# A change to a kernel

A Trainium2 kernel in raw Bass. Each change is traced through the code before it is run; then its result is given, and at the end why.

## The inputs

From the reference program:

~~~python
D_MODEL = 2048
BATCH = 1
SEQ = 256
DEPTH = 1
DEC_BATCH = 1
DEC_SEQ = 64
PAST_LEN = 256
CHUNK = 64
M_HEADS = 8
M_DK = 128
M_DV = 128
F_BIAS = 3.0
A_HEADS = 8
A_KV = 2
A_DH = 128
I_HEADS = 8
I_DH = 64
TOPK_MAX = 256
Q_BLOCK = 128
N_MEM = 256
C_HEADS = 4
C_DH = 256
N_BRANCH = 3
BRANCH_W = 1024
D_FF = 5632
CONV_W = 3
ROPE_THETA = 500000.0
ROPE_FRAC = 4
EPS = 1e-6
NEG = -1e30
IN_SPLITS = (M_HEADS * M_DK, M_HEADS * M_DK, M_HEADS * M_DV, M_HEADS * M_DV, M_HEADS, M_HEADS,
             A_HEADS * A_DH, A_KV * A_DH, A_KV * A_DH, I_HEADS * I_DH, I_DH, I_HEADS,
             C_HEADS * C_DH, N_BRANCH * D_MODEL)
IN_WIDTH = sum(IN_SPLITS)
kernel_name = "hybrid_mlstm_dsa_memxattn_convffn_step"
_drawn_inputs = setup_inputs
def setup_inputs(seed: int = 0) -> dict:
    key = jax.random.key(seed)
    ks = jax.random.split(key, 28)
    f32 = jnp.float32
    def nrm(k, shape, scale=1.0):
        return jax.random.normal(k, shape, f32) * scale
    F2 = 2 * D_FF
    return {
        "x_prompt": nrm(ks[0], (BATCH, SEQ, D_MODEL)),
        "x_sample": nrm(ks[1], (DEC_BATCH, DEC_SEQ, D_MODEL)),
        "mem_prompt": nrm(ks[2], (BATCH, N_MEM, D_MODEL)),
        "cache_dsa_k": nrm(ks[3], (DEPTH, DEC_BATCH, PAST_LEN, A_KV, A_DH)),
        "cache_dsa_v": nrm(ks[4], (DEPTH, DEC_BATCH, PAST_LEN, A_KV, A_DH)),
        "cache_dsa_kidx": nrm(ks[5], (DEPTH, DEC_BATCH, PAST_LEN, I_DH)),
        "state_mlstm_C": nrm(ks[6], (DEPTH, DEC_BATCH, M_HEADS, M_DV, M_DK), M_DK ** -0.5),
        "state_mlstm_n": nrm(ks[7], (DEPTH, DEC_BATCH, M_HEADS, M_DK), M_DK ** -0.5),
        "state_mlstm_m": nrm(ks[8], (DEPTH, DEC_BATCH, M_HEADS)),
        "state_ffn_conv": nrm(ks[9], (DEPTH, DEC_BATCH, CONV_W - 1, F2)),
        "cache_mem_k": nrm(ks[10], (DEPTH, DEC_BATCH, N_MEM, C_HEADS, C_DH)),
        "cache_mem_v": nrm(ks[11], (DEPTH, DEC_BATCH, N_MEM, C_HEADS, C_DH)),
        "g_mix": 1.0 + nrm(ks[12], (DEPTH, D_MODEL), 0.05),
        "w_in": nrm(ks[13], (DEPTH, D_MODEL, IN_WIDTH), D_MODEL ** -0.5),
        "b_igate": nrm(ks[14], (DEPTH, M_HEADS), 0.1),
        "b_fgate": F_BIAS + nrm(ks[15], (DEPTH, M_HEADS), 0.5),
        "w_branch": nrm(ks[16], (DEPTH, N_BRANCH, BRANCH_W, D_MODEL), BRANCH_W ** -0.5),
        "w_out": nrm(ks[17], (DEPTH, D_MODEL, D_MODEL), D_MODEL ** -0.5),
        "g_mem": 1.0 + nrm(ks[18], (DEPTH, D_MODEL), 0.05),
        "w_mem_kv": nrm(ks[19], (DEPTH, D_MODEL, 2 * C_HEADS * C_DH), D_MODEL ** -0.5),
        "g_ffn": 1.0 + nrm(ks[20], (DEPTH, D_MODEL), 0.05),
        "w_up": nrm(ks[21], (DEPTH, D_MODEL, F2), D_MODEL ** -0.5),
        "conv_w": nrm(ks[22], (DEPTH, CONV_W, F2), CONV_W ** -0.5),
        "conv_b": nrm(ks[23], (DEPTH, F2), 0.02),
        "w_down": nrm(ks[24], (DEPTH, D_FF, D_MODEL), D_FF ** -0.5),
        "g_final": 1.0 + nrm(ks[25], (D_MODEL,), 0.05),
    }
def setup_inputs(seed=0):
    import zlib
    import numpy as np
    out = dict(_drawn_inputs(seed))
    spreads = {}
    factors = {'conv_b': 4.487}
    for name, (base, spread) in spreads.items():
        noise = np.random.default_rng([zlib.crc32(name.encode()), seed]).standard_normal(out[name].shape)
        drawn = base * np.exp(spread * noise) if base else spread * noise
        out[name] = __import__('jax').numpy.asarray(drawn.astype(out[name].dtype))
    for name, factor in factors.items():
        out[name] = (out[name] * factor).astype(out[name].dtype)
    return out
~~~

## The kernel

This version passes the check below. Parts that the changes do not touch are left out, as marked.

~~~python
from contextlib import ExitStack, contextmanager
import numpy as np
import concourse.bass as bass
from concourse import mybir
F32 = mybir.dt.float32
F32R = mybir.dt.float32r
ACT = mybir.ActivationFunctionType
ALU = mybir.AluOpType
AX = mybir.AxisListType
ds = bass.ds
P = 128
D = 2048
TP, TS = 256, 64
T = TP + TS
PAST = 256
SS = PAST + TS
CH = 64
NCH = T // CH
KT = D // P
# ... lines 20 to 52 left out
X_ROWS = (P, P, TS)
KEYS = P + TP
Y_BATCHES = ((0, 0), (0, 1), (1, 0), (1, 1), (2, 0), (2, 1), (0, 2), (0, 3), (1, 2), (1, 3))
# ... lines 56 to 69 left out
C_COS128, C_SIN128, C_COS64, C_SIN64 = (384 + n * T for n in range(4))
# ... lines 71 to 98 left out
        self.eng, self.sem, self.n, self.base = eng, sem, 0, 0
# ... lines 100 to 112 left out
class Place:
# ... lines 114 to 121 left out
    def through(self, j):
        return self.lap * RING + (self.u + j + 1 + RING)
    def split(self, j):
        return self.lap * RING + (self.u + j + 1)
    def bank(self, t):
        return (self.t + t) % 2
    def bank_free(self, t):
        return self.pair + ((self.t + t) // 2 + 1)
    def bank_read(self, t):
# ... lines 131 to 134 left out
def layer(nc, a, o):
    with ExitStack() as ctx:
# ... lines 137 to 139 left out
        R_XN = R_RING + 3 * RING * UK * P * 4
        R_BC = R_XN + 2 * KT * T * 4
        R_BA = R_BC + 2 * 8 * T * 4
        R_BB = R_BA + 2 * 8 * T * 4
        R_K = R_BB + 2 * 8 * T * 4
        R_S = R_K + CW * 4
        R_W = R_S + 4224
        def at(name, off, shape, dt=F32):
            size = int(np.prod(shape)) * 4
            assert off + size <= END, name
            return nc.alloc_sbuf_tensor_at(name, [P] + shape, dt, offset=BASE + off)
# ... lines 151 to 197 left out
        cq_all = wc("c_q_features", [2, 2, T + CH])
# ... lines 199 to 204 left out
        kTs = wb("kT_sample", [2, SS])
        vnp = wb("v_prompt", [2, 256])
        vns = wb("v_new", [256])
        cvB = wb("cache_v", [2, 256])
        iw = wb("index_weights", [3, IH])
        acol = wb("ig_minus_b_cols", [3, MH])
        msk = wb("mask_bias", [KEYS + SS])
        rb = Region(R_BB, R_K)
        iqT = rb("index_qT", [4, T])
        ki2 = rb("index_kT", [T])
        kic = rb("index_kT_cache", [PAST])
        c_p = at("c_probs", rb.off, [3, NMEM])
        rlp = rb("relu_prompt", [2, KEYS])
        c_pT = at("c_probsT", rb.off, [2, T])
        rls = rb("relu_sample", [2, SS])
        xr = rb("gate_rows", [2, XW])
        ra = Region(R_BA, R_BB)
        vraw = ra("vT_raw", [2, T])
        ifw = ra("if_iw_raw", [T])
# ... lines 224 to 228 left out
        a_all = wa("a_features", [2, 4, T + CH])
# ... lines 230 to 241 left out
        qs = wp("q_sample", [2, 2, TS])
# ... lines 243 to 247 left out
        wt = Region(R_W + 2 * 4 * 4 * (T + CH), R_W + 2 * 4 * 4 * (T + CH) + 4 * (2 * KEYS + 3 * P))
        pTp = wt("probsT_prompt", [2, KEYS])
        pTs = wt("probsT_sample", [3 * P])
        wg = Region(R_W, WE)
        mghi = wg("merged_hi", [KT, T], F32R)
        mglo = wg("merged_lo", [KT, T], F32R)
        kg = Region(R_K + C_COS128 * 4, R_S)
        th = kg("gate_tanh", [3, T])
# ... lines 256 to 263 stand in the diff
        E2 = T + 4
        ext = wf("u_ext", [2, E2])
        cbuf = wf("conv", [2, E2])
        gth = wf("ffn_tanh", [E2])
        ybuf = wf("y", [T])
        fnv = wf("ffn_norm_var", [3, T])
        hg = at("h_scaled", R_BA, [KT, TP])
        hgs = at("h_scaled_sample", R_BA + KT * TP * 4, [KT, TS])
        ytok = at("y_tokens", R_XN, [3, D])
        gates = nc.dram_tensor("gate_scratch", (MH, 2, XW), F32, kind="Internal").ap()
        psum = [ctx.enter_context(nc.psum_tensor(f"bank{n}", [P, 512], F32)) for n in range(8)]
        G, M = psum[0:2], psum[2:8]
        y_banks = M[0:5] + G
        K_BANKS = ((M[4], M[5]), (M[2], M[3]), (M[0],), (M[4], M[5]))
        def sem(name):
            return ctx.enter_context(nc.semaphore(name))
        tables_in, cache_in, gains_in, ident_in, rows_in = (sem(n) for n in ("tables_in", "cache_in", "gains_in", "identity_in",
                                                                             "rows_in"))
        mem_in, x_in = [sem(f"mem_in{n}") for n in range(4)], [sem(f"x_in{n}") for n in range(4)]
        mem_first, raw_first, hi_first, lo_first = (sem(n + "_first") for n in ("mem", "raw", "w_hi", "w_lo"))
        raw_in = [sem(f"raw_in{n}") for n in range(RING)]
        w_hi, w_lo, w_used = sem("w_hi"), sem("w_lo"), sem("w_used")
        bank_read = [sem("bank_read0"), sem("bank_read1")]
        act_own, dve_own = sem("act_own"), sem("dve_own")
        sp_passed, pool_passed, dve_passed = (sem(n) for n in ("sp_passed", "pool_passed", "dve_passed"))
        mm_hi, mm_lo = (sem("mem_" + n) for n in ("hi", "lo"))
        t_ones, t_zero, t_sq, t_red, t_sum, t_tot, t_inv, t_dg, t_row, x_red, x_sum, p_own = (
            sem(n) for n in ("sqrt_ones", "zeros", "squares", "mem_square_parts", "mem_square_sums", "totals", "inverse_rms", "inverse_diagonal", "inverse_rows",
                             "x_square_parts", "x_square_sums", "pool_own"))
        sums, variances, roots = sem("sums"), sem("variances"), sem("roots")
        n_x, n_hi, n_lo = sem("norm_x"), sem("norm_hi"), sem("norm_lo")
        c_pad, a_pad = sem("c_q_padding"), sem("a_padding")
        t_minv = sem("mem_inverse_row_read")
        hT_in, hT_rest = sem("hT_in"), sem("hT_rest")
        c_kf, c_ck, c_cv, c_mvn, c_ko, c_vo = (sem("c_" + n) for n in (
            "k_features", "cache_k", "cache_v", "v_tokens", "k_out", "v_out"))
        c_sc, c_nm, c_exp, c_pn, c_pt, c_pTa, c_pTd, c_pv, c_hi, c_lo = (sem("c_" + n) for n in (
            "scores", "negmax", "exp", "probs", "transposes", "pT_act", "pT_dve", "values", "hi", "lo"))
        b_vx, b_gx, b_v, b_if, b_iw, b_sw, b_rp, b_kio, b_vo = (
            sem("b_" + n) for n in ("v_transposed", "gates_transposed", "v_tokens", "if_rows",
                                    "index_w", "swapped", "roped", "k_out", "v_out"))
        i_lg, i_relu, i_acc = (sem("i_" + n) for n in ("logits", "relu", "score"))
        g_0, g_f8, g_l, g_a, g_X, g_xo, g_mo = (sem("g_" + n) for n in ("zeros", "f_rows", "ln", "ig_minus_b", "rows",
                                                                         "rows_out", "m_out"))
        a_dm, a_De, a_s0, a_vn, a_sd, a_tok, a_s1, a_dn, a_hn, a_hT, a_co, a_cn, a_ga, a_hi, a_lo, a_out = (
            sem("a_" + n) for n in ("masked", "decays", "scores", "v_tokens", "decayed", "values", "states", "denominators",
                                    "h_tokens", "h_turned", "C_prompt", "C_sample", "gated", "hi", "lo", "C_out"))
        g_e = sem("g_exp_minus_m")
        a_de, a_cs = ([sem(f"a_{n}{e}") for e in range(2)] for n in ("rows_in", "state_in"))
        r_own, q_sw, q_rope, q_sc, q_nm, q_exp, q_pn, q_pt, q_pT, q_pv, q_hi, q_lo = (
            sem("q_" + n) for n in ("rotating", "swapped", "roped", "scores", "negmax", "exp", "probs",
                                    "transposes", "pT", "values", "hi", "lo"))
# ... lines 316 to 322 stand in the diff
        def v_units(w, slot):
# ... lines 324 to 331 stand in the diff
            else:
                eng.dma_start(o["y_sample"], ytok[:, 2, 0:D // 2]).then_inc(y_out, 16)
        def kv_stored(eng):
            eng.wait_ge(c_ko, 16 * CHD)
            eng.wait_ge(c_vo, 16 * CHD)
        block = ctx.enter_context(nc.Block())
        @block.sync
        def _(sp):
            sp.dma_start(gcols[:, :, :].rearrange("p g k -> p (g k)"), a["gain_cols"]).then_inc(gains_in, 16)
            def mem_half(n, done):
                sp.dma_start(memT[:, 2 * n:2 * n + 2, :].rearrange("p k t -> p (k t)"),
                             a["memT"][:, n * 2 * NMEM:(n + 1) * 2 * NMEM]).then_inc(done, 16)
            def mem_chunk(n):
                sp.dma_start(memT[:, 4 * n:4 * n + 4, :].rearrange("p k t -> p (k t)"),
# ... lines 346 to 349 left out
            def columns():
                sp.dma_start(ccols[:, :, :].rearrange("p j f -> p (j f)"), a["conv_cols"]).then_inc(rows_in, 16)
                sp.dma_start(mcol[0:MH, :], a["m_state_col"]).then_inc(rows_in, 16)
                sp.dma_start(gbias[0:MH, :], a["if_bias"]).then_inc(rows_in, 16)
            def identity():
                sp.dma_start(K[:, 0:C_FIRST], a["tables"][:, 0:C_FIRST]).then_inc(ident_in, 16)
            def tables():
                sp.dma_start(K[:, C_FIRST:CW], a["tables"][:, C_FIRST:CW]).then_inc(tables_in, 16)
            def load(pl, j, src, n=UK):
                sp.wait_ge(w_lo, pl.free(j))
                sp.sem_inc(sp_passed, 1)
                sp.dma_start(raw[:, pl.slot(j), 0:n, :].rearrange("p k c -> p (k c)"), src).then_inc(raw_in[pl.slot(j)], 16)
# ... lines 362 to 366 left out
            sp.dma_start(first[:, 0:4, :].rearrange("p k c -> p (k c)"), a["w_mem"][0][:, 0:4 * P]).then_inc(raw_first, 16)
# ... lines 368 to 404 left out
            for g in range(GROUPS):
# ... lines 406 to 414 left out
                with sp.Fori(1, KT // 2) as i:
# ... lines 416 to 420 left out
            for n in (0, 1, 2, 4):
                y_store(sp, n)
            kv_stored(sp)
            sp.wait_ge(b_vo, 32)
            sp.wait_ge(b_kio, 48)
# ... lines 426 to 432 stand in the diff
            pe.sem_inc(c_pv, 2)
            def multiply(pl, t, units, n, m=P, parts=None, each=None, c0=0, between=None):
                b = pl.bank(t)
                pe.wait_ge(bank_read[b], pl.bank_free(t))
                out = G[b][0:m, c0:n]
                for un, (j, hi, lo, k0, nk) in enumerate(units):
# ... lines 439 to 442 left out
                    pe.wait_ge(w_lo, pl.through(j))
# ... lines 444 to 451 left out
                    last.then_inc(w_used, 1)
            def tile_x(pl, t, j, each=None, c0=0):
                multiply(pl, t, [(j, xhi, xlo, 0, UK), (j + 1, xhi, xlo, UK, UK)], T, each=each, c0=c0)
            def k_unit(pl, head, j, un):
                h, l = v_units(whi, pl.slot(j)), v_units(wlo, pl.slot(j))
                for k in range(4):
                    k_ = 4 * un + k
                    if j == 0 and k == 2:
                        pe.wait_ge(w_lo, pl.through(0))
# ... lines 461 to 474 left out
                last.then_inc(w_used, 1)
            def v_unit(pl, j, un):
# ... lines 477 to 484 left out
                last.then_inc(w_used, 1)
            def turn(out, in_):
                return pe.transpose(out, in_, ident[0:in_.shape[0], 0:in_.shape[0]])
            def mm(out, lhsT, rhs, first=True, last=True):
                return pe.matmul(out, lhsT, rhs, start=first, stop=last)
# ... lines 490 to 495 left out
            def inverse_rows(n, width):
                pe.wait_ge(t_dg, n + 1)
                mm(M[n][:, 0:width], K[:, C_ONE:C_ONE + P], diag[:, 0:width]).then_inc(t_row, 1)
            def c_scores(h):
                pe.wait_ge(c_kf, CHD)
                pe.wait_ge(c_ck, h * 16 + 16)
                for n in (T_CQ + 2 * h, T_CQ + 2 * h + 1):
                    pe.wait_ge(bank_read[plc.bank(n)], plc.bank_read(n))
# ... lines 504 to 536 left out
            for j, (kind, h, un) in enumerate(KV_UNITS):
# ... lines 538 to 545 left out
                if kind == "v" and un == 0:
                    for m in range(2):
                        pe.wait_ge(bank_read[m], plc.bank_free(2 * h + m))
# ... lines 549 to 552 left out
                pe.wait_ge(*((w_lo, plc.through(j)) if j else (lo_first, 1)))
# ... lines 554 to 562 left out
            for t in range(9):
# ... lines 564 to 566 left out
                if t == 4:
                    pe.wait_ge(c_lo, 2 * CHD + 2)
                    pe.wait_ge(cache_in, 64)
# ... lines 570 to 574 left out
                if t == 5:
                    pe.wait_ge(g_a, 1)
                    for u in range(3):
                        n = P if u < 2 else TS
# ... lines 579 to 581 left out
                if t >= 5:
                    n = t - 5
                    pe.wait_ge(b_rp, n + 2)
                    if n:
                        pe.wait_ge(i_relu, 4 * n)
                    for e in range(2):
                        q = 64 * e
                        mm(M[3 + e][:, 0:P], iqT[q:q + 64, n, 0:P], ki2[q:q + 64, 0:P])
                        mm(M[3 + e][:, P:KEYS], iqT[q:q + 64, n, P:TP], ki2[q:q + 64, 0:TP]).then_inc(i_lg, 1)
                    for e in range(2):
                        q, b = 64 * e, M[(5, 0)[e]]
                        mm(b[0:TS, 0:PAST], iqT[q:q + 64, n, TP:T], kic[q:q + 64, :])
                        mm(b[0:TS, PAST:SS], iqT[q:q + 64, n, TP:T], ki2[q:q + 64, TP:T]).then_inc(i_lg, 1)
            def head(i, e):
                return place(U_A + 8 * e, T_A + 4 * e, i, 16, 8)
            def a_scores(pl, i, e):
                q, k, v = (a_all[:, e, n, :] for n in range(3))
                pe.wait_ge(a_pad, 1)
                pe.wait_ge(bank_read[pl.bank(1)], pl.bank_read(1))
                pe.wait_ge(bank_read[pl.bank(2)], pl.bank_read(2))
                pe.wait_ge(a_cs[e], i * 16 + 16)
                for s in range(3):
                    turn(M[0][:, s * P:s * P + P], k[:, s * P:s * P + P])
                mm(M[2][:, 0:TP], k[:, 0:P], q[:, 0:TP])
                mm(M[2][:, TP:KEYS], k[:, P:TP], q[:, P:TP])
                mm(M[2][:, KEYS:KEYS + P], k[:, TP:TP + P], q[:, TP:TP + P])
# ... lines 608 to 610 left out
            def a_values(h, e):
# ... lines 612 to 620 left out
                mm(out[2], qi[:, :], cs[:, e, 0:P + 1], False, True).then_inc(a_tok, 1)
                mm(M[3][:, 0:P + 1], w[0], v[0], True, False)
                mm(M[3][:, 0:P + 1], w[1], v[1], False, True)
                mm(M[3][:, P + 1:2 * P + 2], w[2], v[2]).then_inc(a_s1, 1)
# ... lines 625 to 631 left out
            for t in range(4):
                tile_x(pl, t, 2 * t)
                if t == 0:
                    pe.wait_ge(i_relu, 16)
                    pe.wait_ge(b_iw, 2)
                    pe.wait_ge(g_e, 1)
                    for n in (7, 8):
                        pe.wait_ge(bank_read[plb.bank(n)], plb.bank_read(n))
# ... lines 640 to 667 left out
            def q_scores(i):
# ... lines 669 to 676 left out
                mm(M[2][:, 0:SS], qs[:, i % 2, :, :].rearrange("p e t -> p (e t)"), kTs[:, j, :]).then_inc(q_sc, 1)
# ... lines 678 to 690 left out
            def q_values(i):
# ... lines 692 to 699 left out
                mm(M[4][:, 0:P], vns[:, v], pTs[:, 2 * P:3 * P], False, True).then_inc(q_pv, 1)
# ... lines 701 to 740 left out
            pe.wait_ge(h_lo, UK)
            def h_sums():
                pe.wait_ge(h_sum, KT + 1)
                mm(M[0][:, 0:T], K[:, C_ONE:C_ONE + P], hacc[:, 0:T]).then_inc(sums, 1)
            multiply(pl, 0, [(0, xhi, xlo, 0, UK), (1, xhi, xlo, UK, UK)], T, parts=(h_lo, KT), between=h_sums)
            tile_x(pl, 1, 2)
            for g in range(GROUPS):
# ... lines 748 to 753 left out
                for part in range(2):
                    for e in range(2):
                        b = pl.bank(e)
                        if part == 0:
                            pe.wait_ge(bank_read[b], pl.bank_free(e))
# ... lines 759 to 761 left out
                        pe.wait_ge(w_lo, pl.through(j))
                        for k in range(KD[part]):
                            h, l = whi[:, pl.slot(j), k, :], wlo[:, pl.slot(j), k, :]
                            y = part * KD[0] + k
                            pe.matmul(G[b][:, 0:T], h, yhi[:, y, :], start=part == 0 and k == 0, stop=False)
                            pe.matmul(G[b][:, 0:T], h, ylo[:, y, :], start=False, stop=False)
                            last = pe.matmul(G[b][:, 0:T], l, yhi[:, y, :], start=False,
                                             stop=part == 1 and k == KD[1] - 1)
                        last.then_inc(w_used, 1)
                with pe.Fori(1, KT // 2) as i:
                    pl = place(U_F + g * UF_G + 4 * GT, T_F + g * TF_G + 2 * GT, i, 4, 2)
                    for e in range(2):
                        multiply(pl, e, [(2 * e, yhi, ylo, 0, KD[0]), (2 * e + 1, yhi, ylo, KD[0], KD[1])], T)
            pl = place(UNITS - 4, T_END - 2)
            def y_turns(n0, n1):
                for n in range(n0, n1):
# ... lines 778 to 784 stand in the diff
                        x = hg[:, 4 * q + k, u * P:u * P + P] if u < 2 else hgs[:, 8 * q + 2 * k:8 * q + 2 * k + 2, :].rearrange("p k t -> p (k t)")
                        last = pe.transpose(y_banks[n % 7][:, k * P:k * P + P], x, ident)
                    last.then_inc(y_T, 1)
            y_turns(0, 1)
            ones = K[:, C_ONE:C_ONE + 1]
# ... lines 790 to 798 stand in the diff
        def _(act):
            act.sem_inc(f_us, 1)
            act.sem_inc(bank_read[0], 1)
            act.sem_inc(bank_read[1], 1)
            def split(pl, *units):
                for j in units:
                    j += LEAD
                    act.wait_ge(raw_in[pl.slot(j)], pl.loads(j))
                    act.wait_ge(w_used, pl.free(j))
                    act.copy(whi[:, pl.slot(j), :, :], raw[:, pl.slot(j), :, :]).then_inc(w_hi, 1)
            def read_tile(pl, t, j, out, m=P, n=T, func=ACT.Copy, scale=1.0, bias=None):
                act.wait_ge(w_used, pl.through(j))
                kw_ = {} if bias is None else {"bias": bias}
                b = pl.bank(t)
                act.activation(out, G[b][0:m, 0:n], func, scale=scale, **kw_).then_inc(bank_read[b], 1)
# ... lines 814 to 820 left out
            def squares(n, x):
# ... lines 822 to 824 left out
                act.activation(out, x, ACT.Square).then_inc(t_sq, 1)
# ... lines 826 to 862 left out
            def v_tokens(p):
                act.wait_ge(t_inv, 1)
                act.wait_ge(w_used, pl.through(KV_LAST["v", p]))
                for m in range(2):
                    act.activation(mv[:, 2 * p:2 * p + 2, m, :], G[m][:, :].rearrange("p (h c) -> p h c", h=2), ACT.Identity,
                                   scale=mnv[:, m:m + 1]).then_inc(bank_read[m], 1)
                for m in range(2):
                    act.wait_ge(bank_read[m], pl.bank_read(2 * p + m))
                act.sem_inc(c_mvn, 2)
# ... lines 872 to 896 left out
            def relus(n):
                for e in range(2):
                    act.wait_ge(i_lg, 4 * n + e + 1)
                    if n:
                        act.wait_ge(i_acc, 6 * (n - 1) + 2 * e + 2)
                    act.activation(rlp[:, e, :], M[3 + e][:, 0:KEYS], ACT.Relu, scale=0.125).then_inc(i_relu, 1)
# ... lines 903 to 958 left out
            def a_his(h):
                act.wait_ge(a_ga, h + 1)
                act.activation(bhi[0][:, ds(h, 1), :].rearrange("p o t -> p (o t)"), ga[:, :], ACT.Copy,
                               scale=0.5).then_inc(a_hi, 1)
            def a_head(pl, h, e, lo, stored):
                for t in range(4):
                    split(pl, 2 * t, 2 * t + 1)
                    if t == 0:
                        if h is not None:
                            a_exps(h, 1 - e)
                        if lo is not None:
                            act.wait_ge(a_lo, lo)
# ... lines 971 to 973 left out
                        else:
# ... lines 975 to 978 left out
                            act.copy(vns[0:TS, :], M[1][0:TS, 0:256]).then_inc(b_v, 1)
# ... lines 980 to 1020 left out
            for t in range(AH):
# ... lines 1022 to 1027 left out
                act.wait_ge(w_used, pl.through(2 * t + 1))
# ... lines 1029 to 1031 left out
                act.copy(qs[:, i % 2, e, :], G[b][:, TP:T]).then_inc(bank_read[b], 1)
# ... lines 1033 to 1046 left out
            def merge_tiles(i, stages):
                pl = place(U_G, T_G, i, 36, 24)
                for n in range(4):
# ... lines 1050 to 1057 left out
                    for b in range(3):
                        split(pl, 9 * n + 6 + b)
# ... lines 1060 to 1062 left out
                    act.activation(mghi[:, i * 4 + n, :], acc[:, :], ACT.Copy, scale=0.5).then_inc(m_hi, 1)
            act.wait_ge(q_rope, AH)
            act.wait_ge(a_out, 32 * MH)
            act.wait_ge(b_vo, 32)
            merge_tiles(0, (((q_pTs, 2), (q_exps, 3)), ((q_his, 2),), ((q_pTs, 3),)))
            for i in range(1, KT // 4):
                merge_tiles(i, ())
# ... lines 1070 to 1076 stand in the diff
                pl = place(U_O, T_O, i, 4, 2)
                for e in range(2):
                    split(pl, 2 * e, 2 * e + 1)
                    square(pl, e, i * 2 + e, i * 2 + (e + 1))
                    act.activation(xhi[:, i * 2 + e, :], hT[:, i * 2 + e, :], ACT.Identity,
                                   scale=gcols[:, 2, ds(i * 2 + e, 1)]).then_inc(h_hi, 1)
            def conv_inputs(pl, e, pair, col):
                act.copy(ext[:, e, TP + 2:TP + 4], ccols[:, 4:6, col]).then_inc(f_ext, 1)
                act.wait_ge(f_ext, pair * 2 + (e + 1))
                act.wait_ge(bank_read[pl.bank(e)], pl.bank_read(e))
                act.activation(cbuf[:, e, 0:T + 2], ext[:, e, 2:E2], ACT.Identity, scale=ccols[:, 2, ds(col, 1)],
# ... lines 1088 to 1090 left out
            def y_part(f, pair):
                act.wait_ge(f_y, pair + 2)
                act.activation(yhi[:, f, :], ybuf[:, :], ACT.Copy, scale=0.5).then_inc(f_hi, 1)
            def up(g, f, first):
                pl = place(U_F + g * UF_G, T_F + g * TF_G, f, 4, 2)
                pair = f + g * GT
                split(pl, 0, 1)
                if not first:
                    y_part(f - 1, pair - 1)
                elif g == 0:
                    root(3, T, fnv)
                conv_inputs(pl, 0, pair, pair)
                split(pl, 2, 3)
# ... lines 1104 to 1111 stand in the diff
                up(g, 0, True)
                with act.Fori(1, GT) as f:
                    up(g, f, False)
                y_part(GT - 1, g * GT + (GT - 1))
                u0, t0 = U_F + g * UF_G + 4 * GT, T_F + g * TF_G + 2 * GT
                if g < GROUPS - 1:
                    with act.Fori(0, KT // 2) as i:
                        split(place(u0, t0, i, 4, 2), 0, 1, 2, 3)
            pl = place(u0, t0)
            split(pl, 0, 1, 2, 3)
            h_tail(pl, 0, 0)
            with act.Fori(1, KT // 2 - 1) as i:
                pl = place(u0, t0, i, 4, 2)
                split(pl, 0, 1)
                h_tail(place(u0 - 4, t0 - 2, i, 4, 2), 1, i * 2 - 1)
                split(pl, 2, 3)
                h_tail(pl, 0, i * 2)
            pl = place(UNITS - 4, T_END - 2)
            split(pl, 0, 1)
# ... lines 1131 to 1140 stand in the diff
                    act.wait_ge(f_rms, 3)
                act.activation(ytok[:, u, q * 4 * P:(q + 1) * 4 * P], y_banks[n % 7][:, :], ACT.Identity,
                               scale=fnv[:, 2, u:u + 1]).then_inc(y_act, 1)
            y_store(act, 3)
        @block.vector
        def _(dve):
            own = Steps(dve, dve_own)
            dve.sem_inc(w_lo, RING)
            dve.sem_inc(c_lo, 2)
            for s_ in (m_sum, m_lo, f_y, f_lo):
                dve.sem_inc(s_, 1)
            f32 = lambda ap: ap.bitcast(F32)
            def split(pl, *units):
                for j in units:
                    j += LEAD
                    dve.wait_ge(w_hi, pl.split(j))
                    dve.tensor_tensor(wlo[:, pl.slot(j), :, :], raw[:, pl.slot(j), :, :],
                                      f32(whi[:, pl.slot(j), :, :]), ALU.subtract).then_inc(w_lo, 1)
            def read_tile(pl, t, j, out, m=P, n=T):
                dve.wait_ge(w_used, pl.through(j))
                b = pl.bank(t)
                dve.tensor_copy(out, G[b][0:m, 0:n]).then_inc(bank_read[b], 1)
            def lo_part(out, x, hi, done):
                dve.tensor_tensor(out, x, f32(hi), ALU.subtract).then_inc(done, 1)
            def rms(which, n, total, v):
                dve.tensor_scalar(v[:, 0, 0:n], total, 1.0 / D, EPS, ALU.mult, ALU.add).then_inc(variances, 1)
# ... lines 1167 to 1179 left out
            def square_part(n):
# ... lines 1181 to 1184 left out
                dve.tensor_tensor(sq_part[:, n, 0:NMEM], x[:, 0:NMEM], x[:, NMEM:512], ALU.add).then_inc(t_red, 1)
            def square_sum():
# ... lines 1187 to 1189 left out
                dve.tensor_tensor(sq_sum[:, 0, 0:NMEM], sq_part[:, 0, 0:NMEM], sq_part[:, 1, 0:NMEM], ALU.add).then_inc(t_sum, 1)
# ... lines 1191 to 1205 left out
            def inverse_row(n, out, width):
# ... lines 1207 to 1209 left out
                if n == 0:
                    dve.sem_inc(t_minv, 1)
            def k_features(h):
                dve.wait_ge(w_used, pl.through(KV_LAST["k", h]))
                if len(K_BANKS[h]) == 1:
                    for e in range(2):
                        last = dve.tensor_tensor(kf[:, h, e, :], K_BANKS[h][0][:, e * NMEM:e * NMEM + NMEM], minv[:, :], ALU.mult)
# ... lines 1217 to 1225 left out
                for e in range(2):
                    last = dve.tensor_tensor(kf[:, h, e, :], kf[:, h, e, :], minv[:, :], ALU.mult)
                last.then_inc(c_kf, 1)
            def x_scaled(q):
                if q >= 2:
                    dve.wait_ge(n_lo, q - 1)
                for k in (2 * q, 2 * q + 1):
                    last = dve.scalar_tensor_tensor(xsc[:, q % 2, k % 2, :], xT[:, k, :], gcols[:, 0, k:k + 1], inv[:, :],
# ... lines 1234 to 1307 left out
            def a_rows():
                for half, x, t0, t1 in parts:
                    last = dve.tensor_tensor(arow[0:MH, t0:t0 + CH], g_i[0:MH, t0:t0 + CH], xr[0:MH, half, x:x + CH],
# ... lines 1311 to 1319 left out
            def x_rows():
                for half, x, t0, t1 in parts:
                    y = xr[0:MH, half, x:x + t1 - t0]
                    last = dve.tensor_tensor(y, y, mrow[0:MH, t0:t1], ALU.subtract)
                last.then_inc(g_X, 1)
            score = [msk[0:P, 0:P], msk[0:P, P:KEYS], msk[0:TS, KEYS:KEYS + SS]]
# ... lines 1326 to 1442 left out
            def a_gated(h, e):
                dve.wait_ge(a_hT, h + 1)
                dve.scalar_tensor_tensor(ga[:, :], a_buf[:, e, 3, :], 1.0, M[5][:, 0:T], ALU.add, ALU.mult).then_inc(a_ga, 1)
# ... lines 1446 to 1449 left out
            def a_head(pl, i, h, e, rounds, stored):
                before = None if isinstance(h, int) and h == 0 else h - 1
                for t in range(4):
# ... lines 1453 to 1455 left out
                    if t == 1:
                        dve.wait_ge(w_used, pl.through(3))
                        dve.tensor_scalar(a_buf[:, e, 1, :], G[pl.bank(1)][:, 0:T], P ** -0.5, None, ALU.mult)\
                           .then_inc(bank_read[pl.bank(1)], 1)
# ... lines 1460 to 1471 left out
            dve.wait_ge(i_acc, 6 * 4)
# ... lines 1473 to 1500 left out
            def q_probs(i):
# ... lines 1502 to 1508 left out
                dve.tensor_scalar(ps[:, 0:SS], ps[:, 0:SS], q_st[:, 0, 4:5], None, ALU.mult).then_inc(q_pn, 1)
            def q_los(i):
                dve.wait_ge(q_hi, i + 1)
                lo, hi = blo[1][:, 2 * i:2 * i + 2, :], f32(bhi[1][:, 2 * i:2 * i + 2, :])
# ... lines 1513 to 1516 left out
            for t in range(AH):
# ... lines 1518 to 1521 left out
                dve.wait_ge(bank_read[pl.bank(t)], pl.bank_read(t))
# ... lines 1523 to 1537 left out
            def merge_tiles(i, stages):
                pl = place(U_G, T_G, i, 36, 24)
                for n in range(4):
                    for b in range(3):
                        split(pl, 9 * n + 2 * b, 9 * n + 2 * b + 1)
                        if n == 0 and stages:
                            for stage, j in stages[b]:
                                stage(j)
                    for m, b in enumerate(BRANCHES):
                        t = 6 * n + 3 + m
                        split(pl, 9 * n + 6 + m)
                        if n == 0 and m == 1 and stages:
                            q_los(3)
                        dve.wait_ge(w_used, pl.through(9 * n + 6 + m))
                        if m == 0:
                            dve.wait_ge(m_lo, i * 4 + (n + 1))
                        bank = pl.bank(t)
                        dve.scalar_tensor_tensor(gtmp[:, :] if m else acc[:, :], th[:, b, :], 1.0, G[bank][:, 0:T],
                                                 ALU.add, ALU.mult).then_inc(bank_read[bank], 1)
                        dve.wait_ge(bank_read[bank], pl.bank_read(t))
                        if m:
                            add = dve.tensor_tensor(acc[:, :], acc[:, :], gtmp[:, :], ALU.add)
                            if m == 1:
                                own.did(add)
                                own.settle()
                            else:
                                add.then_inc(m_sum, 1)
# ... lines 1565 to 1570 left out
            for i in range(1, KT // 4):
                merge_tiles(i, ())
            def add_h(pl, e, k, j=None):
                dve.wait_ge(w_used, pl.through(2 * e + 1 if j is None else j))
                b = pl.bank(e)
                dve.tensor_tensor(hT[:, k, :], hT[:, k, :], G[b][:, 0:T], ALU.add).then_inc(bank_read[b], 1)
# ... lines 1577 to 1583 stand in the diff
                def parts(e):
                    k = i * 2 + e
                    add_square(i * 2 + (e + 1), i * 2 + (e + 1))
                    dve.wait_ge(h_hi, i * 2 + (e + 1))
                    dve.scalar_tensor_tensor(xlo[:, k, :], hT[:, k, :], gcols[:, 2, ds(k, 1)], f32(xhi[:, k, :]),
                                             ALU.mult, ALU.subtract).then_inc(h_lo, 1)
                split(pl, 0, 1)
                dve.wait_ge(there, 16)
                add_h(pl, 0, i * 2)
                split(pl, 2, 3)
                parts(0)
                add_h(pl, 1, i * 2 + 1)
# ... lines 1596 to 1600 left out
            def taps(e, pair, col, pl):
                dve.wait_ge(w_used, pl.through(2 * e + 1))
# ... lines 1603 to 1605 left out
                dve.tensor_tensor(ext[:, e, TP + 4:E2], G[b][:, TP:T], fnv[:, 2, TP:T], ALU.mult).then_inc(bank_read[b], 1)
                dve.wait_ge(bank_read[b], pl.bank_read(e))
# ... lines 1608 to 1639 left out
            for g in range(GROUPS):
# ... lines 1641 to 1645 left out
                if g < GROUPS - 1:
                    pl = place(u0, t0)
                    split(pl, 0, 1, 2)
                    add_h(pl, 0, 0, 2)
                    split(pl, 3)
                    add_h(pl, 1, 1, 3)
                    with dve.Fori(1, KT // 2) as i:
                        pl = place(u0, t0, i, 4, 2)
                        for e in range(2):
# ... lines 1655 to 1660 stand in the diff
            add_h(pl, 0, 0, 2)
            split(pl, 3)
            add_h(pl, 1, 1, 3)
            add_square(KT + 1, KT + 2)
            with dve.Fori(1, KT // 2 - 1) as i:
                pl = place(u0, t0, i, 4, 2)
                split(pl, 0, 1)
                add_square(i * 2 + KT, i * 2 + (KT + 1))
                add_h(pl, 0, i * 2)
                split(pl, 2, 3)
                add_square(i * 2 + (KT + 1), i * 2 + (KT + 2))
                add_h(pl, 1, i * 2 + 1)
# ... lines 1673 to 1688 stand in the diff
                    dve.wait_ge(f_rms, 3)
                dve.tensor_scalar(ytok[:, u, q * 4 * P:(q + 1) * 4 * P], y_banks[n % 7][:, :],
                                  fnv[:, 2, u:u + 1], None, ALU.mult).then_inc(y_dve, 1)
        @block.gpsimd
        def _(pool):
            def wait(s_, value):
                pool.wait_ge(s_, value)
                pool.sem_inc(pool_passed, 1)
            def k_load(h):
                if h:
                    pool.wait_ge(c_sc, h)
# ... lines 1700 to 1710 left out
            def x_square_part(c):
                pool.wait_ge(t_sq, c + 5)
                x = sq[:, c % 2, :, :].rearrange("p k t -> p (k t)")
                pool.tensor_tensor(x[:, 0:2 * T], x[:, 0:2 * T], x[:, 2 * T:4 * T], ALU.add).then_inc(p_own, 1)
# ... lines 1715 to 1717 left out
                pool.tensor_tensor(sq_part[:, c % 2, :], x[:, 0:T], x[:, T:2 * T], ALU.add).then_inc(x_red, 1)
                pool.wait_ge(x_red, c + 1)
                if c:
                    out = sq_sum[:, 1, :] if c == 3 else sq_part[:, c % 2, :]
                    pool.tensor_tensor(out, sq_part[:, 0, :], sq_part[:, 1, :], ALU.add).then_inc(x_sum if c == 3 else p_own, 1)
                else:
                    pool.sem_inc(p_own, 1)
# ... lines 1725 to 1733 left out
            pool.memset(cq_all[:, :, :, T:T + CH], 0.0).then_inc(c_pad, 1)
            k_load(0)
            v_load(0)
            pool.dma_start(cvB[:, :, :], a["cache_dsa_v"][0, 0].rearrange("(u p) j d -> p u (j d)", p=P)).then_inc(cache_in, 16)
            pool.dma_start(kTs[:, :, 0:PAST], a["cache_dsa_kT"]).then_inc(cache_in, 16)
            for h in range(2, CHD):
                k_store(h)
                v_store(h)
            plc = place(U_C, T_C)
            pool.wait_ge(c_mvn, CHD)
            pool.wait_ge(c_kf, CHD)
            for n in range(2):
                pool.dma_start(kic[64 * n:64 * n + 64, :], a["cache_dsa_kidxT"]).then_inc(cache_in, 16)
            for h in range(1, CHD):
                k_load(h)
                v_load(h)
            pool.memset(zrow[0:MH, :], 0.0)
            pool.memset(xr[0:MH, :, :], 0.0)
            pool.memset(iqT[:, :, 0:CH], 0.0).then_inc(g_0, 1)
            pool.wait_ge(tables_in, 16)
            cos64, sin64 = K[:, C_COS64:C_COS64 + T], K[:, C_SIN64:C_SIN64 + T]
            cos128, sin128 = K[0:32, C_COS128:C_COS128 + T], K[0:32, C_SIN128:C_SIN128 + T]
            def rope(n, swapped, parts, cos, sin, done):
                own = 2 * n + 2
                pool.tensor_tensor(swapped, swapped, sin, ALU.mult).then_inc(r_own, 1)
                for x, lo, hi in parts:
                    last = pool.tensor_tensor(x, x, cos[:, lo:hi], ALU.mult)
                last.then_inc(r_own, 1)
                pool.wait_ge(r_own, own)
                for x, lo, hi in parts:
                    last = pool.tensor_tensor(x, x, swapped[:, lo:hi], ALU.add)
                last.then_inc(done, 1)
            pool.wait_ge(b_sw, 1)
            rope(0, rt[:, 0, :], [(ki2[:, :], 0, T)], cos64, sin64, b_rp)
            for n in range(4):
                pool.wait_ge(b_sw, n + 2)
                rope(n + 1, rt[:, (n + 1) % 2, CH:T], [(iqT[:, n, CH:T], 0, T - CH)], cos64[:, CH:T], sin64[:, CH:T], b_rp)
            pool.wait_ge(g_X, 1)
            pool.dma_start(gates[:, :, :], xr[0:MH, :, :]).then_inc(g_xo, 16)
            pool.dma_start(o["p_m"][0].rearrange("o h -> h o"), mrow[0:MH, TP - 1:TP]).then_inc(g_mo, 16)
            pool.dma_start(o["s_m"][0].rearrange("o h -> h o"), mrow[0:MH, T - 1:T]).then_inc(g_mo, 16)
            for j in range(2):
                pool.wait_ge(b_sw, j + 6)
                r = rt[0:32, (j + 5) % 2, :]
                rope(j + 5, r, [(kTp[0:32, j, :], 0, TP), (kTs[0:32, j, PAST:SS], TP, T)], cos128, sin128, b_rp)
# ... lines 1779 to 1798 left out
            pool.memset(a_all[:, :, 0:3, T:T + CH], 0.0).then_inc(a_pad, 1)
# ... lines 1800 to 1805 left out
            pool.wait_ge(b_rp, 7)
            pool.dma_start(o["p_k"], kTp[:, :, :]).then_inc(b_kio, 16)
            pool.dma_start(o["s_k"], kTs[:, :, PAST:SS]).then_inc(b_kio, 16)
            pool.dma_start(o["kidx"], ki2[0:64, :]).then_inc(b_kio, 16)
# ... lines 1810 to 1892 left out
~~~

## The check

Each version is built for the chip and then run in the instruction-level simulator with its race detector on. The run must end, and the outputs must be finite and agree with the reference within bounds. A version can fail by a data race, a semaphore race, a deadlock, NaN or inf, wrong values, a read of memory that it has not written, or a refusal by the build. The simulator fills memory that was never written with NaN and refuses most reads of bytes that still belong to an earlier tile.

## Change 1, to the kernel above

~~~diff
--- before.py
+++ after.py
@@ -256,8 +256,9 @@
         acc = kg("merged_sum", [T])
         gtmp = wg("merged_tmp", [T])
         hT = at("hT", R_BC, [KT, T])
-        h2 = at("h_square", R_K + C_COS128 * 4, [T])
-        hacc = at("h_square_sum", R_K + (C_COS128 + T) * 4, [3 * P])
+        h2_all = at("h_square", R_K + C_COS128 * 4, [3 * P])
+        h2 = h2_all[:, 0:T]
+        hacc = at("h_square_sum", R_K + (C_COS128 + 3 * P) * 4, [3 * P])
         wf = Region(R_W, WE)
         yhi = wf("y_hi", [GT, T], F32R)
         ylo = wf("y_lo", [GT, T], F32R)
@@ -316,7 +317,7 @@
         m_sum, m_hi, m_lo = (sem("m_" + n) for n in ("sum", "hi", "lo"))
         f_us, f_ext, f_c0, f_conv, f_th, f_y, f_hi, f_lo, f_rms = (
             sem("f_" + n) for n in ("state", "ext", "tap2", "conv", "tanh", "y", "hi", "lo", "rms"))
-        h_sq, h_sum, h_hi, h_lo, h_g = (sem("h_" + n) for n in ("square", "square_sum", "hi", "lo", "scaled"))
+        h_sq, h_sum, h_hi, h_lo, h_g, h_last = (sem("h_" + n) for n in ("square", "square_sum", "hi", "lo", "scaled", "last_tile"))
         y_T, y_act, y_dve, y_out, u_out = (
             sem(n) for n in ("y_transposed", "y_tokens_act", "y_tokens_dve", "y_out", "u_out"))
         KD = (UK, GT - UK)
@@ -324,8 +325,15 @@
             return w[:, slot, :, :].rearrange("p (k two) c -> p k (two c)", two=2)
         def y_store(eng, n):
             u, half = Y_BATCHES[2 * n][0], Y_BATCHES[2 * n][1] // 2
-            eng.wait_ge(y_act, n + 1)
-            eng.wait_ge(y_dve, n + 1)
+            if n == 0:
+                for e in range(2):
+                    eng.wait_ge(y_act, e + 1)
+                    eng.wait_ge(y_dve, e + 1)
+                    c = slice(4 * P * e, 4 * P * (e + 1))
+                    eng.dma_start(o["y_prompt"][0].rearrange("(u p) n -> u p n", p=P)[0][:, c], ytok[:, 0, c]).then_inc(y_out, 16)
+                return
+            eng.wait_ge(y_act, n + 2)
+            eng.wait_ge(y_dve, n + 2)
             if u < 2:
                 c = slice(half * (D // 2), (half + 1) * (D // 2))
                 eng.dma_start(o["y_prompt"][0].rearrange("(u p) n -> u p n", p=P)[u][:, c], ytok[:, u, c]).then_inc(y_out, 16)
@@ -426,7 +434,7 @@
             sp.wait_ge(g_mo, 32)
             sp.wait_ge(a_out, 32 * MH)
             sp.wait_ge(u_out, 16)
-            sp.wait_ge(y_out, 80)
+            sp.wait_ge(y_out, 96)
         @block.tensor
         def _(pe):
             pe.sem_inc(w_used, RING)
@@ -778,7 +786,9 @@
                     u, q = Y_BATCHES[n]
                     pe.wait_ge(h_g, 8 * q + 8 if u == 2 else 4 * q + 4)
                     if n >= 7:
-                        pe.wait_ge(y_dve if (n - 7) % 2 else y_act, (n - 7) // 2 + 1)
+                        pe.wait_ge(y_act, n - 6)
+                        if n < 9:
+                            pe.wait_ge(y_dve, n - 6)
                     elif n >= 5:
                         pe.wait_ge(bank_read[n - 5], pl.bank_read((n - 5 - pl.bank(0)) % 2))
                     for k in range(4):
@@ -790,9 +800,9 @@
             pe.wait_ge(h_sum, 2 * KT + 1)
             for u in range(3):
                 mm(M[5][:, u:u + 1], hacc[:, u * P:u * P + P], ones, u == 0, False)
-            pe.wait_ge(h_sq, 2 * KT)
-            for u in (2, 0, 1):
-                last = mm(M[5][0:X_ROWS[u], u:u + 1], h2[:, u * P:u * P + X_ROWS[u]], ones, False, u == 1)
+            for u in range(3):
+                pe.wait_ge(h_sq, 2 * KT + u)
+                last = mm(M[5][:, u:u + 1], h2_all[:, u * P:u * P + P], ones, False, u == 2)
             last.then_inc(sums, 1)
             y_turns(1, len(Y_BATCHES))
         @block.scalar
@@ -1070,7 +1080,13 @@
             def square(pl, e, k, summed):
                 act.wait_ge(bank_read[pl.bank(e)], pl.bank_read(e))
                 act.wait_ge(h_sum, summed)
-                act.activation(h2[:, :], hT[:, k, :], ACT.Square).then_inc(h_sq, 1)
+                act.activation(h2, hT[:, k, :], ACT.Square).then_inc(h_sq, 1)
+            def last_square():
+                act.wait_ge(h_sum, 2 * KT + 1)
+                for u in range(3):
+                    act.wait_ge(h_last, u + 1)
+                    t = slice(u * P, u * P + X_ROWS[u])
+                    act.activation(h2[:, t], hT[:, KT - 1, t], ACT.Square).then_inc(h_sq, 1)
             for k0, k1, done in ((0, 2, hT_in), (2, KT, hT_rest)):
                 act.dma_start(hT[:, k0:k1, :].rearrange("p k t -> p (k t)"), a["xT"][:, k0 * T:k1 * T]).then_inc(done, 16)
             with act.Fori(0, KT // 2) as i:
@@ -1104,8 +1120,11 @@
                 act.wait_ge(f_conv, pair * 2 + 1)
                 act.activation(gth[:, 0:T + 2], cbuf[:, 0, 0:T + 2], ACT.Tanh, scale=0.5).then_inc(f_th, 1)
                 conv_inputs(pl, 1, pair, pair + FT)
-            def h_tail(pl, e, k):
-                square(pl, e, k, k + (KT + 2))
+            def h_tail(pl, e, k, last=False):
+                if last:
+                    last_square()
+                else:
+                    square(pl, e, k, k + (KT + 2))
                 act.activation(hg[:, k, :], hT[:, k, 0:TP], ACT.Identity, scale=gcols[:, 3, ds(k, 1)])
                 act.activation(hgs[:, k, :], hT[:, k, TP:T], ACT.Identity, scale=gcols[:, 3, ds(k, 1)]).then_inc(h_g, 1)
             for g in range(GROUPS):
@@ -1131,10 +1150,14 @@
             h_tail(place(UNITS - 8, T_END - 4), 1, KT - 3)
             act.activation(fnv[:, 1, 8:9], fnv[:, 2, 8:9], ACT.Sqrt)
             for e in range(2):
-                h_tail(pl, e, KT - 2 + e)
+                h_tail(pl, e, KT - 2 + e, e == 1)
             root(4, 3, fnv)
             act.wait_ge(f_rms, 2)
-            for n in range(0, len(Y_BATCHES), 2):
+            for n in range(2):
+                act.wait_ge(y_T, n + 1)
+                act.activation(ytok[:, 0, n * 4 * P:n * 4 * P + 2 * P], y_banks[n][:, 0:2 * P], ACT.Identity,
+                               scale=fnv[:, 2, 0:1]).then_inc(y_act, 1)
+            for n in range(2, len(Y_BATCHES), 2):
                 u, q = Y_BATCHES[n]
                 act.wait_ge(y_T, n + 1)
                 if u == 2:
@@ -1577,7 +1600,7 @@
             def add_square(squared, summed):
                 dve.wait_ge(h_sq, squared)
                 dve.wait_ge(h_sum, summed)
-                dve.tensor_tensor(hacc[:, 0:T], hacc[:, 0:T], h2[:, :], ALU.add).then_inc(h_sum, 1)
+                dve.tensor_tensor(hacc[:, 0:T], hacc[:, 0:T], h2, ALU.add).then_inc(h_sum, 1)
             dve.memset(hacc[:, :], 0.0).then_inc(h_sum, 1)
             def out_pair(i, there):
                 pl = place(U_O, T_O, i, 4, 2)
@@ -1655,6 +1678,7 @@
                             split(pl, 2 * e, 2 * e + 1)
                             add_h(pl, e, i * 2 + e)
             dve.wait_ge(variances, 3)
+            dve.memset(h2_all[:, T:3 * P], 0.0)
             dve.memset(hacc[:, :], 0.0).then_inc(h_sum, 1)
             pl = place(u0, t0)
             split(pl, 0, 1, 2)
@@ -1673,16 +1697,25 @@
             pl = place(UNITS - 4, T_END - 2)
             split(pl, 0, 1)
             add_square(2 * KT - 2, 2 * KT - 1)
-            for e in range(2):
-                add_h(pl, e, KT - 2 + e)
-                if e == 0:
-                    add_square(2 * KT - 1, 2 * KT)
+            add_h(pl, 0, KT - 2)
+            add_square(2 * KT - 1, 2 * KT)
+            dve.wait_ge(w_used, pl.through(3))
+            b = pl.bank(1)
+            for u in range(3):
+                t = slice(u * P, u * P + X_ROWS[u])
+                dve.tensor_tensor(hT[:, KT - 1, t], hT[:, KT - 1, t], G[b][:, t], ALU.add).then_inc(h_last, 1)
+            dve.wait_ge(h_last, 3)
+            dve.sem_inc(bank_read[b], 1)
             dve.wait_ge(sums, 2)
             rms(3, 3, M[5][:, 0:3], fnv)
             dve.wait_ge(dve_own, own.n)
             dve.sem_inc(f_rms, 2)
             dve.tensor_copy(fnv[TS:P, 2, 2:3], fnv[0:TS, 2, 2:3]).then_inc(f_rms, 1)
-            for n in range(1, len(Y_BATCHES), 2):
+            for n in range(2):
+                dve.wait_ge(y_T, n + 1)
+                dve.tensor_scalar(ytok[:, 0, n * 4 * P + 2 * P:(n + 1) * 4 * P], y_banks[n][:, 2 * P:4 * P],
+                                  fnv[:, 2, 0:1], None, ALU.mult).then_inc(y_dve, 1)
+            for n in range(3, len(Y_BATCHES), 2):
                 u, q = Y_BATCHES[n]
                 dve.wait_ge(y_T, n + 1)
                 if u == 2:
~~~

### Trace

1. The hunks in order.
   - `h2_all` is [3*P] at `C_COS128`. `h2` becomes its first T columns, and `hacc` moves up by 64 floats.
   - The new semaphore is `h_last`.
   - `y_store(0)` becomes two DMAs. The other stores wait for `n + 2`, and the final `y_out` wait becomes 96.
   - The `y_turns` waits for n >= 7 change. The last sums on `M[5]` read `h2_all` per u.
   - ACT gains `last_square`, and `h_tail` gains `last`. Token batches 0 and 1 are split between ACT and DVE.
   - DVE gains a memset of `h2_all[:, T:3 * P]`. The last `add_h` becomes three slices plus `sem_inc(bank_read[b], 1)`.

2. Space. From the start of `kg`, `h2_all` takes floats 0..384 and `hacc` takes 384..768. `th` takes 0..960 and `acc` 960..1280, so both new tensors stay inside bytes that `th` already used. The cosine and sine tables begin at the same offset and span 4 * 320 = 1280 floats, so nothing passes `R_S` in this range. Is `th` still being read when `hacc` is cleared? Its printed reader is DVE itself (`th[:, b, :]`), and DVE waits for the `bank_read` count that this read raises (`pl.bank_read(t)`) before it clears `hacc`. The old `hacc` at 320..704 crossed the same two `th` rows. Closed.

3. Are the padding columns 320..384 of `h2_all` written before PE reads them? `dve.memset(h2_all[:, T:3 * P], 0.0)` stands before `dve.memset(hacc[:, :], 0.0).then_inc(h_sum, 1)` on the same FIFO engine. PE waits for `h_sum` at `2 * KT + 1`, a much later DVE increment. ACT squares touch only 0..320, so they do not collide with the memset. Closed.

4. `h_sum` with KT = 16. The first memset gives 1, the first phase reaches 17, and the second memset gives 18. `add_square(KT + 1, KT + 2)` gives 19. The loop i = 1..6 adds 12, giving 31. The next two calls wait for (30, 31) and (31, 32) and give 32 and 33. PE waits for 33 and `last_square` waits for 33. That covers DVE's read of square 14 before ACT overwrites `h2`. Closed.

5. `h_sq`. Sixteen squares in phase one and fifteen ordinary ones give 31. The three slices give 32, 33 and 34. PE waits for `2 * KT + u`: 32, 33, 34. Slice u=0 is columns 0:128, u=1 is 128:256, and u=2 is 256:320 plus zeros to 384. While PE reads slice 0, ACT writes disjoint columns. No DVE wait uses the larger count. Closed.

6. Values in `M[5]`. The first three matmuls are `mm(M[5][:, u:u + 1], hacc[...], ones, u == 0, False)`. The first clears the bank's bits, and the other two overwrite other columns, as the Trainium skill's PSUM page states. The next three add to the same columns on all 128 partitions. For u = 2, partitions 64..127 receive 0 + 0, because `hacc[:, T:]` and the pad are zero. The variance is then EPS and finite, and those rows of `fnv` are later replaced by the tensor_copy. The stop flag moves to u == 2, which is the last issued, and `sums` is incremented from it. Closed.

7. The last tile on DVE. `dve.wait_ge(w_used, pl.through(3))` equals the `2 * e + 1` wait that `add_h` made for e = 1. Three adds cover 0:128, 128:256 and 256:320, with `h_last` 1, 2, 3. ACT reads slice u after `h_last` u+1, while DVE writes other columns. `hg` and `hgs` follow the third wait on ACT. `bank_read[b]` is raised by the sequencer, and a sequencer increment does not prove completion of earlier engine work. Can it fire before the reads of `G[b]` end? `dve.wait_ge(h_last, 3)` stands in front of it, and 3 is the third add's completion. The bank still gets one increment for the tile, so PE's `pl.bank_read` target for n = 5, 6 holds. Closed.

8. Is there a cycle? ACT's last square needs `h_last`. DVE reaches that after `add_square(31, 32)`, which needs the square of k = 14. ACT issues that square in the preceding `h_tail`. No cycle.

9. Token counts. ACT handles half batches 0, 1 (`y_act` 1, 2), then 2, 4, 6, 8 (3..6). DVE handles halves 0, 1, then 3, 5, 7, 9 (3..6). Stores: n=1 needs batches 2 and 3 at count 3; n=2 needs 4 and 5 at 4; n=3 needs 6 and 7 at 5; n=4 needs 8 and 9 at 6. All equal `n + 2`. `y_store(0)` waits for both counts at e+1 and copies 512 columns of each batch. The DMAs number 2+1+1+1 on sync and 1 on ACT: 6 * 16 = 96. Closed.

10. Bank reuse by PE. n = 7 refills `M[0]` after `y_act` 1 and `y_dve` 1, the two halves of batch 0. n = 8 refills `M[1]` after 2 and 2. n = 9 refills `M[2]`, read only by ACT as its third batch: `y_act` 3. Each wait covers every reader. Closed.

11. Concurrent readers. ACT reads `y_banks[n][:, 0:2 * P]` and DVE reads `y_banks[n][:, 2 * P:4 * P]` for n = 0, 1. Both wait only for `y_T` and for the inverse rms. Nothing orders them, and after `f_rms` reaches 2 both start within a small DVE copy of each other, so they overlap in one bank on all quadrants. The Trainium skill's PSUM page reports that ScalarE-read against VectorE-read in one bank and quadrant raises a collision on the chip, disjoint columns included. As a memory race there is none: both only read, and their `ytok` outputs are disjoint. The check runs in a simulator. Whether its bank-conflict rule covers two reads, or only a write beside another access, is not settled by the printed text. This point stays open and is the one real risk.

12. Legality. Each DVE instruction has at most one PSUM tensor input. `h2` as a slice accepts `h2[:, t]`, and `h2` is passed whole as an operand elsewhere. The fp32 matmul operands match the earlier ones. Partition starts are 0. Closed.

13. Weighing. All counts, lifetimes and sums close. The riskiest new access is the split read of `y_banks[0]` and `y_banks[1]` by two engines. PE's reuse is closed by the waits at `n - 6`, while the read beside a read changes no bytes but breaks the chip's bank rule. The forecast is a pass, with a bank conflict (B) as the alternative.

Verdict before the run: it passes the check (chance of passing: 66 in 100).

### Result

The version failed with a data race.

~~~text
PsumBankConflict: PSUM bank conflict (core 0): DVE READ(bank2) and the earlier Activation READ(bank2) both use PSUM bank 2, partitions 0-31, and nothing orders them: the earlier instruction is Activation instruction #1480 and engine DVE is only synchronized with Activation instructions through #1479.
Prior Instruction I-13104 : ACT Activation wait:S[y_transposed]>=1 out=[dt.float32@y_tokens_151_set:[[6144, 128], [1, 256]]] in=[dt.float32@bank2_set:[[512, 128], [1, 256]], 0, dt.float32@ffn_norm_var_148_set+640:[[960, 128], [1, 1]], 0] func=ActivationFunctionType.Identity  update:S[y_tokens_act]++1
Current Instruction I-15747 : DVE TensorScalarPtr wait:S[y_transposed]>=1 out=[dt.float32@y_tokens_151_set+256:[[6144, 128], [1, 256]]] in=[dt.float32@bank2_set+256:[[512, 128], [1, 256]], dt.float32@ffn_norm_var_148_set+640:[[960, 128], [1, 1]]] op0=AluOpType.mult reverse0=False op1=AluOpType.bypass reverse1=False apply_transpose=False is_tensor_scalar_addr=False is_scalar_tensor_tensor=False is_tensor_tensor_scan=False negate_second_output=False  update:S[y_tokens_dve]++1
~~~

## Trying a fix

Step 11 found this fault: bank2 is `M[0]`, that is `y_banks[0]`. Activation #1480 reads its columns 0 to 255 after `y_T` 1, DVE reads 256 to 511 after the same count. `y_banks[1]` has the same unordered pair at n = 1, and one wait mends both.

~~~diff
--- before.py
+++ after.py
@@ -1714,4 +1714,5 @@
             for n in range(2):
                 dve.wait_ge(y_T, n + 1)
+                dve.wait_ge(y_act, n + 1)
                 dve.tensor_scalar(ytok[:, 0, n * 4 * P + 2 * P:(n + 1) * 4 * P], y_banks[n][:, 2 * P:4 * P],
                                   fnv[:, 2, 0:1], None, ALU.mult).then_inc(y_dve, 1)
~~~

ACT's read of batch n raises `y_act` to n + 1 on completion, so DVE's read of that bank now comes after it for n = 0 and 1. ACT can be in `y_banks[1]` while DVE is in `y_banks[0]`. No count changes. ACT waits for no `y_dve` before its last store, so no cycle forms. The remaining risk is a second fault hidden behind this one, in the later batches or the stores; their waits recount correctly. Chance of passing: 91 in 100.

The patched version passed the check.

The pass confirms that the missing order between the two reads was the fault; the patched version was not run on a chip. The wait cures it: for n = 0 and 1 DVE's read of a bank follows ACT's read of that bank. The split batches, the stores and the 96 stay. It gives up the overlap of the two halves within one bank. The wait at n = 1 was not tested alone.

## Why change 1 failed

The deciding rule goes by bank and quadrant, not by column: two engines may not be in the same ones unordered, even when both only read. It is in the message and in the Trainium skill's PSUM page, which counts reads against reads.

Before the change each batch had one reader, ACT for even batches and DVE for odd ones. A bank that was used again was refilled by PE only after the earlier reader's count, so a wait on `y_T` was enough.

A chip would be harmed too when the reads overlap. The page measured `PSUM_COLLISION` and mostly wrong data for ScalarE-read with VectorE-read, disjoint columns included. This kernel on a chip: not run.

The trace in hindsight. Step 11 reached the exact pair of reads and cited the right rule, then left it undecided: "Whether its bank-conflict rule covers two reads, or only a write beside another access, is not settled by the printed text." It allowed for a checker laxer than the chip. The check lists a data race among its failures, and the PSUM page says "reads against reads included" and asks for a semaphore guard by bank and quadrant. Together with the missing order that step 11 itself established, this pointed to a bank conflict.

Its phrase "As a memory race there is none" applied a byte-overlap test where the rule goes by bank. Step 13 then ranked this break below a pass although it called it a breach of the chip's bank rule. Its "changes no bytes" does not hold for what a chip would write to `ytok`: colliding readers mostly get wrong data.

The recounts in steps 4, 5, 9 and 10 hold: `h_sum` reaches 33, `h_sq` 34, `y_act` and `y_dve` 6 each, and six DMAs give 96. The patched version keeps all of them and passes, so no second fault showed.

To carry over. When a change lets two engines access the same quadrant of one PSUM bank, look for a semaphore order between the two accesses, direct or through another engine. Without one it is a bank conflict, even if both only read and their columns are disjoint.
